# A change to a kernel

A Trainium2 kernel in raw Bass. Each change is traced through the code before it is run; then its result is given, and at the end why.

## The inputs

From the reference program:

~~~python
D_MODEL = 1024
BATCH = 1
SEQ = 1024
DEPTH = 2
DEC_BATCH = 8
DEC_SEQ = 1
PAST_LEN = 2048
PAGE_SIZE = 128
N_AB = (DEPTH + 1) // 2
N_C = DEPTH // 2
D_A = D_MODEL // 2
DK_A = 128
H_A = D_A // DK_A
DV_A = D_A // H_A
CHUNK_A = 64
D_B = D_MODEL // 2
HD_B = 64
H_B = D_B // HD_B
N_KV_B = 2
REP_B = H_B // N_KV_B
CMP_BLOCK = 32
CMP_STRIDE = 16
CMP_HIDDEN = 2 * HD_B
SEL_BLOCK = 64
N_SEL = 16
N_LOCAL = 2
WINDOW = 512
WIN_BLOCK = 128
QB_SEL = 64
D_C = D_MODEL
CHUNK_C = 128
G_C = 8
GC_DIM = D_C // G_C
D_FF = 4 * D_MODEL
A_COLS = 4 * D_A
KV_COLS = 2 * N_KV_B * HD_B
B_COLS = D_B + 3 * KV_COLS + 3 * H_B
AB_COLS = A_COLS + B_COLS
ATT_SCALE = HD_B ** -0.5
EPS = 1e-6
BIG = 1e6
kernel_name = "hgrn2_nsa_gmlp_hybrid_step"
_drawn_inputs = setup_inputs
def setup_inputs(seed: int = 0) -> dict:
    key = jax.random.key(seed)
    ks = jax.random.split(key, 32)
    nrm = lambda k, shape, scale: jax.random.normal(k, shape, jnp.float32) * scale
    n_pages = PAST_LEN // PAGE_SIZE
    n_pool = (DEC_BATCH * n_pages * 5) // 4
    w_buf = min(WINDOW, PAST_LEN)
    page_table = jax.random.permutation(ks[0], n_pool)[:DEC_BATCH * n_pages].reshape(DEC_BATCH, n_pages).astype(jnp.int32)
    return {
        "x_prompt": nrm(ks[1], (BATCH, SEQ, D_MODEL), 1.0),
        "x_sample": nrm(ks[2], (DEC_BATCH, DEC_SEQ, D_MODEL), 1.0),
        "cache_cmp_kv": nrm(ks[3], (N_AB, n_pool, PAGE_SIZE, 2, N_KV_B, HD_B), 1.0),
        "cache_sel_kv": nrm(ks[4], (N_AB, n_pool, PAGE_SIZE, 2, N_KV_B, HD_B), 1.0),
        "state_win_kv": nrm(ks[5], (N_AB, DEC_BATCH, w_buf, 2, N_KV_B, HD_B), 1.0),
        "state_hgrn": nrm(ks[6], (N_AB, DEC_BATCH, H_A, DK_A, DV_A), 0.5),
        "page_table": page_table,
        "norm_mix": 1.0 + nrm(ks[7], (DEPTH, D_MODEL), 0.1),
        "norm_ffn": 1.0 + nrm(ks[8], (DEPTH, D_MODEL), 0.1),
        "norm_final": 1.0 + nrm(ks[9], (D_MODEL,), 0.1),
        "w_in_ab": nrm(ks[10], (N_AB, D_MODEL, AB_COLS), D_MODEL ** -0.5),
        "w_out_ab": nrm(ks[11], (N_AB, D_A + D_B, D_MODEL), (D_A + D_B) ** -0.5),
        "hgrn_lower_bounds": nrm(ks[12], (N_AB, D_A), 0.5),
        "hgrn_norm": 1.0 + nrm(ks[13], (N_AB, DV_A), 0.1),
        "cmp_pe": nrm(ks[14], (N_AB, 2, CMP_BLOCK, HD_B), 0.1),
        "cmp_w1": nrm(ks[15], (N_AB, 2, CMP_BLOCK * HD_B, CMP_HIDDEN), (CMP_BLOCK * HD_B) ** -0.5),
        "cmp_w2": nrm(ks[16], (N_AB, 2, CMP_HIDDEN, HD_B), CMP_HIDDEN ** -0.5),
        "w_in_c": nrm(ks[17], (N_C, D_MODEL, 2 * D_C), D_MODEL ** -0.5),
        "ln_c_g": 1.0 + nrm(ks[18], (N_C, D_C), 0.1),
        "ln_c_b": nrm(ks[19], (N_C, D_C), 0.1),
        "w_s": nrm(ks[20], (N_C, G_C, CHUNK_C, CHUNK_C), CHUNK_C ** -0.5),
        "b_s": 1.0 + nrm(ks[21], (N_C, G_C, CHUNK_C), 0.1),
        "w_out_c": nrm(ks[22], (N_C, D_C, D_MODEL), D_C ** -0.5),
        "w_ffn1": nrm(ks[23], (DEPTH, D_MODEL, D_FF), D_MODEL ** -0.5),
        "w_ffn2": nrm(ks[24], (DEPTH, D_FF, D_MODEL), D_FF ** -0.5),
    }
def setup_inputs(seed=0):
    import zlib
    import numpy as np
    out = dict(_drawn_inputs(seed))
    spreads = {}
    factors = {}
    for name, (base, spread) in spreads.items():
        noise = np.random.default_rng([zlib.crc32(name.encode()), seed]).standard_normal(out[name].shape)
        drawn = base * np.exp(spread * noise) if base else spread * noise
        out[name] = __import__('jax').numpy.asarray(drawn.astype(out[name].dtype))
    for name, factor in factors.items():
        out[name] = (out[name] * factor).astype(out[name].dtype)
    return out
~~~

## The kernel

This version passes the check below. Parts that the changes do not touch are left out, as marked.

~~~python
from contextlib import ExitStack
import concourse.bass as bass
from concourse import mybir
F32 = mybir.dt.float32
F32R = mybir.dt.float32r
BF16 = mybir.dt.bfloat16
I32 = mybir.dt.int32
U8 = mybir.dt.uint8
ALU = mybir.AluOpType
ACT = mybir.ActivationFunctionType
AX = mybir.AxisListType
P = 128
D = 1024
SEQ = 1024
NB = 8
T = SEQ + NB
# ... lines 17 to 19 left out
NH = 4
HB = 8
PAST = 2048
WIN = 512
NCMP_P = 63
NCMP_S = 127
# ... lines 26 to 28 left out
UNIT = 1024
def build(nc, x_prompt, x_sample, cache_cmp, cache_sel, state_win, state_hgrn, page_table,
# ... lines 31 to 35 left out
    with ctx:
        A = KT * T * 4
        base = (nc.sbuf_base + 31) // 32 * 32
        R_H = base
        R_X = R_H + A
        R_W = R_X + 2 * A
        R_G = R_W + 2 * 4 * UNIT + 4 * 8 * UNIT
        R_C = R_G + 2 * A
        def at(name, off, shape, dt=F32):
            return nc.alloc_sbuf_tensor_at(name, shape, dt, offset=off)
# ... lines 46 to 55 left out
        def sem(name):
            return ctx.enter_context(nc.semaphore(name))
        psum = ctx.enter_context(nc.psum_tensor("psum", [P, 8, 512], F32))
# ... lines 59 to 70 left out
        lbound = const("lbound", [P, 2, NH])
# ... lines 72 to 133 left out
        dve_c = sem("dve_chain")
        act_c = sem("act_chain")
        s_out = sem("stores")
        chain = {"dve": 0, "act": 0}
        def link(eng, ins):
            s, k = (dve_c, "dve") if eng == "dve" else (act_c, "act")
            chain[k] += 1
            ins.then_inc(s, 1)
            return s, chain[k]
# ... lines 143 to 155 left out
        def sp_units(sp, first, sources, rows=8):
# ... lines 157 to 204 left out
        def t_product(pe, slot, bset, rhs, k0, kn, stride, c0, inc, tiles=None, release=None):
# ... lines 206 to 234 left out
        def n_product(pe, slot, bank, tile, inc, n_inc):
            lo, m = tile * P, (P if tile < NT else NB)
# ... lines 237 to 434 left out
        def last_tile(dve):
            for c in range(3):
                cols = slice(c * TC, (c + 1) * TC)
                ins = dve.tensor_tensor(ftmp[:, 1, cols], pset(1)[:, c, :], fscale[:, cols], ALU.mult)
                if c == 2:
                    ins.then_inc(f_res, 1)
# ... lines 441 to 446 left out
        def dve_ffn(dve, layer, first, behind=None):
# ... lines 448 to 450 left out
            def group(g, behind, thirdwise=False):
                for j in range(4):
# ... lines 453 to 455 left out
                    dve.tensor_tensor(alo[:, j, :], frel[:, j % 2, :], ahi[:, j, :].bitcast(F32),
                                      ALU.subtract).then_inc(f_act, 1)
                for n in range(8):
                    if n % 2 == 0:
                        dve.wait_ge(part_done, g * 4 + (part_base[layer] + n // 2 + 1))
                    else:
                        dve.wait_ge(unit_done, g * 8 + (first + 4 + n // 2 + 1))
# ... lines 463 to 469 left out
                    dve.tensor_tensor(hT[:, n, :], hT[:, n, :], ftmp[:, n % 2, :], ALU.add).then_inc(f_h, 1)
# ... lines 471 to 492 left out
        def sp_gmlp(sp):
# ... lines 494 to 497 left out
            sp.dma_start(lng[:, :], ln_c_g[0:1, :].to_broadcast([P, D])).then_inc(c_in, 16)
            sp.dma_start(lnb[:, :], ln_c_b[0:1, :].to_broadcast([P, D])).then_inc(c_in, 16)
# ... lines 500 to 569 left out
        def act_gmlp(act):
# ... lines 571 to 589 left out
            for k in range(KT):
                act.wait_ge(c_us, k + 1)
                act.activation(uT[:, k, :], uT[:, k, :], ACT.Gelu_apprx_tanh).then_inc(c_u, 1)
# ... lines 593 to 595 left out
            for g in range(8):
                act.wait_ge(c_y, g + 1)
                act.activation(xhi[:, g, :], uT[:, g, :], ACT.Copy).then_inc(c_hi, 1)
        def dve_gmlp(dve):
# ... lines 600 to 608 left out
            for t in range(NT + 1):
                m = P if t < NT else NB
                src = vC[:, t, :] if t < NT else vCs[:, :]
# ... lines 612 to 624 left out
            for t in range(NT + 1):
                m = P if t < NT else NB
                src = vC[:, t, :] if t < NT else vCs[:, :]
# ... lines 628 to 632 left out
                dve.tensor_tensor(src, src, lnb[0:m, :], ALU.add).then_inc(c_vn, 1)
# ... lines 634 to 653 left out
            for n in range(KT):
# ... lines 655 to 659 left out
                dve.tensor_tensor(thirds(hT[:, n, :]), thirds(hT[:, n, :]), pset(n % 2),
                                  ALU.add).then_inc(c_res, 1)
        H = NH * T * 4
# ... lines 663 to 665 left out
        qB = at("qB", R_G + 3 * H, [P, NH, T])
# ... lines 667 to 671 left out
        gateT = at("gateT", R_H + 19296, [56, T])
        wg_raw = at("wg_raw", R_H + 28512, [P, KT, 24])
# ... lines 674 to 679 stand in the diff
        att = at("att", R_H + 19296, [P, 4 * NT, 64])
        hS = at("hS", R_H + 19296, [P, 2, NH, P])
        kbT = at("kbT", R_H + 23392, [P, NH, P])
        hsq = at("hsq", R_H + 25440, [P, NH, P])
        on = at("on", R_H + 27488, [P, NH, P])
# ... lines 685 to 688 left out
        umask = at("umask", R_G + A + 12 * T, [P, 8, P])
        LEVELS = 7
        a_ps = sem("ab_scaled")
        a_ev = sem("ab_activated")
# ... lines 693 to 705 stand in the diff
        V_PAIR = {0: 0, 4: 256}
        AB_END = phases["ab_n"] + 10
        def sp_ab(sp):
# ... lines 709 to 715 left out
                             hT[:, 2 * x:2 * x + 2, :].rearrange("p k t -> p (k t)")).then_inc(s_spill, 16)
            sp_units(sp, phases["ab_t"] + 8, units[8:])
# ... lines 718 to 723 stand in the diff
                sp.wait_ge(a_v, 9 * (x + 2))
                cols = slice(256 * x, 256 * x + 256)
                sp.dma_start(kvs[0:SEQ, cols].rearrange("(i p) c -> p i c", p=P), kvst[:, :, :]).then_inc(a_st, 16)
                sp.dma_start(kvs[SEQ:T, cols], kvst_s[:, :]).then_inc(a_st, 16)
                dst = prompt[x][0, 0].rearrange("(i p) a g d -> p i (a g d)", p=P)
                sp.dma_start(dst, kvst[:, :, :] if x < 2 else kvst[:, 4:8, :]).then_inc(a_st, 16)
                if x < 2:
                    dst = sample[x][0].rearrange("b t a g d -> (b t) (a g d)")
                else:
                    dst = win_sample[0, :, WIN - 1].rearrange("b a g d -> b (a g d)")
                sp.dma_start(dst, kvst_s[:, :]).then_inc(a_st, 16)
        def pe_ab(pe):
            first = phases["ab_t"]
# ... lines 737 to 741 left out
            for u in range(2, 16):
                pe.wait_ge(w_ready, u + 1)
                pe.wait_ge(a_ps, u - 1)
                t_product(pe, u % 4, u % 2, (xhi, xlo), 0, KT, P, 0, unit_done)
            pe.wait_ge(a_wgs, 4)
            pe.wait_ge(a_ps, 15)
# ... lines 748 to 753 left out
            for pair in range(5):
# ... lines 755 to 758 left out
                for t in range(NT + 1):
# ... lines 760 to 762 left out
                    if n == 3:
                        pe.wait_ge(a_ps, 16)
# ... lines 765 to 774 left out
        def act_ab(act):
            act_spread(act, 0, qB[:, NH - 1, :])
            act.wait_ge(s_lb0, 1)
            act.activation(lbound[:, 0, :], lbound[:, 1, :], ACT.Exp).then_inc(s_lb, 1)
            for u in range(12):
                kind, j = u // 4, u % 4
                x = (qT, gT, fT)[kind][:, j, :]
                act.wait_ge(a_ps, u + 1)
                act.activation(x, x, (ACT.Silu, ACT.Silu, ACT.Sigmoid)[kind]).then_inc(a_ev, 1)
            act.wait_ge(a_g, 1)
            act.activation(thirds(gateT[:, :]), psum[0:56, 0:3, 0:TC], ACT.Copy).then_inc(a_gs, 1)
            act.wait_ge(a_g, 2)
            for t in range(NT + 1):
                m = P if t < NT else NB
                act.activation(gates[0:m, t, :], psum[0:m, 6, 24 * t:24 * t + 24], ACT.Sigmoid,
# ... lines 790 to 799 stand in the diff
                .then_inc(a_wgs, 1)
        def dve_bounds(dve):
            dve.wait_ge(s_lb, 1)
            s, v = link("dve", dve.reciprocal(lbound[:, 1, :], lbound[:, 0, :]))
            dve.wait_ge(s, v)
            s, v = link("dve", dve.tensor_tensor(lbound[:, 1, :], lbound[:, 0, :], lbound[:, 1, :], ALU.mult))
# ... lines 806 to 812 stand in the diff
            dve.wait_ge(n_R, 1)
            for u in range(16):
                kind, j = u // 4, u % 4
                dve.wait_ge(unit_done, u + 1)
                dst = thirds((qT, gT, fT, qB)[kind][:, j, :])
                r = thirds(qB[:, NH - 1, :])
                if kind < 3:
                    dve.tensor_tensor(dst, pset(u % 2), r, ALU.mult).then_inc(a_ps, 1)
                else:
                    dve.scalar_tensor_tensor(dst, pset(u % 2), 0.125, r, ALU.mult, ALU.mult).then_inc(a_ps, 1)
                if u == 1:
                    dve_masks(dve)
                if u == 2:
# ... lines 826 to 832 stand in the diff
                                  ALU.mult, ALU.add).then_inc(g_f0, 1)
            for pair in range(5):
                u = phases["ab_n"] + 2 * pair
                for t in range(NT + 1):
# ... lines 837 to 839 left out
                    src = psum[0:(P if t < NT else NB), n % 6, 0:256]
                    if t < NT:
                        dve.wait_ge(part_done, 8 * pair + t + 1)
                        dst = vH[:, t, V_PAIR[pair]:V_PAIR[pair] + 256] if pair in V_PAIR else kvst[:, t, :]
                    else:
                        dve.wait_ge(unit_done, u + 2)
                        dst = vHs[:, V_PAIR[pair]:V_PAIR[pair] + 256] if pair in V_PAIR else kvst_s[:, :]
                    m = P if t < NT else NB
                    dve.tensor_scalar(dst, src, rstd[0:m, 2, t:t + 1], None, ALU.mult).then_inc(a_v, 1)
# ... lines 849 to 896 left out
        def dve_masks(dve):
            dve.wait_ge(s_lm, LM_POOL)
            for b in range(2):
                r = slice(64 * b, 64 * b + 64)
                dve.tensor_copy(diag[r, :], ident[r, r]).then_inc(s_lm, 1)
                dve.tensor_copy(lmask[r, 1, :], umask[r, 0, r]).then_inc(s_lm, 1)
# ... lines 903 to 917 stand in the diff
        hbias = const("hbias", [P, 2])
# ... lines 919 to 922 left out
        cmpmask = const("cmpmask", [P, NT, NCMP_P], BF16)
        m_w = sem("cmp_weights_landed")
        m_kn = sem("new_rows_landed")
# ... lines 926 to 932 left out
        m_xp = sem("row_pairs_ready")
        m_h = sem("cmp_hidden_product")
        m_hg = sem("cmp_hidden_ready")
        m_o = sem("cmp_output_product")
# ... lines 937 to 943 stand in the diff
            return 4 if c == 0 else 8
        GROUPS_BEFORE = [sum(job_tiles(x) for x in range(c)) for c in range(NB + 2)]
        def half_groups(x):
            c, k = divmod(x, 2)
# ... lines 948 to 953 stand in the diff
            pool.memset(cmpmask[:, :, :], 0.0).then_inc(m_cm, 1)
            pool.wait_ge(m_cm, 1)
            pool.affine_select(out=cmpmask[:, :, :], in_=cmpmask[:, :, :], compare_op=ALU.is_ge, fill=NEG,
                               base=-31, pattern=[[P, NT], [-16, NCMP_P]], channel_multiplier=1)\
                .then_inc(m_cm, 1)
        def dve_index(dve):
# ... lines 960 to 962 left out
            for q in range(4):
                r = slice(32 * q, 32 * q + 32)
                dve.tensor_scalar(idx[r, :], v[r, :, q], 32.0, iotm[r, :], ALU.mult, ALU.add).then_inc(m_ix, 1)
# ... lines 966 to 971 left out
        def pages(eng, table, dst, b, tiles, sem_):
# ... lines 973 to 979 left out
        def gather(pool, table, dst, b, sem_):
            view = table.rearrange("n (m e) a g d -> (n m) (e a g d)", e=4)
            for i in range(4):
                pool.indirect_dma_start(out=dst[:, i, :], out_offset=None, in_=view,
                                        in_offset=bass.IndirectOffsetOnAxis(ap=idx[:, b * 4 + i:b * 4 + i + 1], axis=0))\
                    .then_inc(sem_, 16)
        def pool_mid(pool):
            def low(c):
                pool.wait_ge(g_hi, c + 1)
                t = slice(c * P, (c + 1) * P) if c < NT else slice(SEQ, T)
# ... lines 990 to 999 stand in the diff
            def place(l, j):
                n = 4 * l + j
                dve.wait_ge(g_mm, n + 1)
                src = psum[:, 5 + n % 2, :].rearrange("p (x t) -> p x t", x=8)
                dst = att[:, 8 * j:8 * j + 8, :]
                if l == 0:
                    i = dve.tensor_tensor(dst, src, diag[:, :].unsqueeze(1).to_broadcast([P, 8, 64]), ALU.mult)
# ... lines 1007 to 1037 left out
            def permute(c, half):
                dve.wait_ge(m_rows[half], 128 * c)
                dve.wait_ge(m_T, half_groups(2 * c - 1)[min(2 * half + 1, job_tiles(c - 1) // 2 - 1)][0] + 1)
                for e in range(2):
                    ins = dve.tensor_copy(
                        prow[:, 4 * half:4 * half + 4, :, :].rearrange("p m a (e d) -> p m a e d", e=2)[:, :, :, e, :],
                        rows[:, half, :, 256 * e:256 * e + 256].rearrange("p m (a d) -> p m a d", a=4))
                    if e == 0:
                        link("dve", ins)
                ins.then_inc(m_pr, 1)
            def outputs(c):
                dve.wait_ge(m_o, c + 1)
                if c == 0:
                    dve.tensor_copy(kcTp[:, :, :].rearrange("p g n -> p (g n)"), psum[:, 4, 0:2 * NCMP_P]).then_inc(m_oe, 1)
                    dve.tensor_copy(vcp[0:NCMP_P, :, :].rearrange("p g d -> p (g d)"), psum[0:NCMP_P, 4, P:2 * P])\
                        .then_inc(m_oe, 1)
# ... lines 1054 to 1059 stand in the diff
                if c == 0:
                    dve.tensor_copy(hS[:, 0, :, :], src).then_inc(g_S, 1)
# ... lines 1062 to 1064 left out
                for h in range(NH):
                    last = dve.scalar_tensor_tensor(hS[:, c % 2, h, :], hS[:, (c - 1) % 2, h, :],
                                                    fT[:, h, c * P:c * P + 1], src[:, h, :], ALU.mult, ALU.add)
# ... lines 1068 to 1075 left out
            def normed(c):
# ... lines 1077 to 1080 left out
                dve.tensor_tensor(on[:, :, :], psum[:, 7, :].rearrange("p (h e) -> p h e", h=NH),
                                  hss[:, 2, :].unsqueeze(2).to_broadcast([P, NH, P]), ALU.mult).then_inc(g_on, 1)
            dve.wait_ge(unit_done, AB_END)
            dve.wait_ge(g_f0, NH)
            for half in range(2):
                t = slice(512 * half, 512 if half == 0 else T)
                dve.tensor_scalar(kE[:, :, t], fT[:, :, t], -1.0, 1.0, ALU.mult, ALU.add).then_inc(g_k0, 1)
            dve.wait_ge(a_st, 64 * 3)
            dve.wait_ge(s_lm, LM_ALL)
            for l in range(LEVELS):
                if l == 5:
                    outputs(0)
# ... lines 1093 to 1098 stand in the diff
                    sample_state(3 * (l - 3))
                update(l, 1)
                if l in (3, 4, 5):
# ... lines 1102 to 1107 stand in the diff
            permute(3, 1)
            update(LEVELS, 1)
            dve.wait_ge(g_sstd, 1)
            s, v = link("dve", dve.reciprocal(oss[:, 2, :], oss[:, 2, :]))
            dve.wait_ge(s, v)
            s, v = link("dve", dve.tensor_tensor(oss[:, 0, :], oss[:, 0, :], oss[:, 2, :], ALU.mult))
# ... lines 1114 to 1119 stand in the diff
                    outputs((c + 1) // 2 + 1)
                    permute((c + 7) // 2, 0)
# ... lines 1122 to 1124 left out
                dve.wait_ge(g_sq, c + 1)
                dve.tensor_reduce(hss[:, 0, :], hsq[:, :, :], AX.X, ALU.add).then_inc(g_rd, 1)
# ... lines 1127 to 1139 stand in the diff
                c, k = divmod(x, 2)
                for gi, half, g in half_groups(x)[part]:
# ... lines 1142 to 1162 stand in the diff
                if c >= 1:
                    act.wait_ge(g_kv, c)
                act.activation(kbT[:, :, :].rearrange("p h t -> p (h t)"), psum[:, 5, :], ACT.Copy).then_inc(g_kev, 1)
            def high(c):
                act.wait_ge(g_y, c + 1)
                t = slice(c * P, (c + 1) * P)
                act.activation(xhi[:, 0:NH, t], gT[:, :, t], ACT.Copy).then_inc(g_hi, 1)
            def permute(c, half):
                if c == 0:
                    act.wait_ge(m_rowp, 32)
                else:
                    act.wait_ge(m_rows[half], 128 * c)
                    act.wait_ge(m_T, half_groups(2 * c - 1)[min(2 * half + 1, job_tiles(c - 1) // 2 - 1)][0] + 1)
                for e in range(2):
                    ins = act.activation(
# ... lines 1178 to 1181 left out
                ins.then_inc(m_pr, 1)
            def decayed(b):
                for h in range(NH):
                    ins = act.activation(hSs[:, b, h, :], hSs[:, b, h, :], ACT.Copy, scale=fT[:, h, SEQ + b:SEQ + b + 1])
                    if h < NH - 1:
                        link("act", ins)
                ins.then_inc(g_sp, 1)
            act.wait_ge(unit_done, AB_END)
# ... lines 1190 to 1201 stand in the diff
            for b in range(3):
                decayed(b)
            for l in range(2, LEVELS):
# ... lines 1205 to 1212 left out
                if l == 6:
# ... lines 1214 to 1217 left out
                    act.activation(hv[64:P, :, :, 64:P], av[64:P, :, :, :], ACT.Copy).then_inc(g_ha, 1)
                    act.activation(hv[0:64, :, :, 0:64], av[0:64, :, :, :], ACT.Copy).then_inc(g_ha, 1)
# ... lines 1220 to 1258 left out
            act.activation(xhi[:, 0:NH, SEQ:T], gT[:, :, SEQ:T], ACT.Copy).then_inc(g_hi, 1)
# ... lines 1260 to 1264 left out
        def pe_mid(pe):
# ... lines 1266 to 1289 left out
            def transposes(x, gi, half, g):
                c, k = divmod(x, 2)
                pe.wait_ge(m_pr, GROUPS_BEFORE[c] // 4 + half + 1)
                if gi >= 2:
                    pe.wait_ge(m_xp, gi - 1)
                for q in range(4):
                    last = pe.transpose(psum[:, gi % 2, q * P:(q + 1) * P], prow[:, 4 * half + q, 2 * k + g, :],
                                        ident[:, :])
# ... lines 1298 to 1314 stand in the diff
                        transposes(x + 1, *follow[q])
                    if between:
                        between(q)
            def outputs(c):
                n = NCMP_P if c == 0 else NCMP_S
                pe.wait_ge(m_hg, 2 * c + 2)
# ... lines 1321 to 1327 stand in the diff
                                      start=True, stop=True)
# ... lines 1329 to 1335 stand in the diff
                if b >= 1:
                    pe.wait_ge(g_sS, b)
                pe.matmul(psum[:, 7, :], ident[0:NB, b:b + 1].to_broadcast([NB, P]), vHs[:, :],
# ... lines 1339 to 1363 left out
            for gi, r, g in half_groups(0):
                transposes(0, gi, r, g)
# ... lines 1366 to 1372 stand in the diff
                b0 = 3 * (l - 3)
# ... lines 1374 to 1428 left out
        def sp_mid(sp):
# ... lines 1430 to 1436 left out
            for e in range(2):
                sp.dma_start(rows[:, 0, :, 256 * e:256 * e + 256],
                             kvs[0:SEQ, 0:256].rearrange("(m p e) c -> e p m c", p=P, e=2)[e]).then_inc(m_rowp, 16)
            sp.dma_start(pe_rows[:, :], cmp_pe[0].rearrange("k (j e) d -> (k j) (e d)", e=2)).then_inc(m_w, 16)
            sp.dma_start(w2c[:, :, :], cmp_w2[0].rearrange("k p d -> p k d")).then_inc(m_w, 16)
# ... lines 1442 to 1448 left out
            sp.wait_ge(s_out, stores[0])
# ... lines 1450 to 1455 stand in the diff
        kdup = at("kdup", R_G + 32768, [P, NT, 4, 2, 64])
        pbuf = at("pbuf", R_G + 32768, [P, 2, SEQ])
        ptb = at("ptb", R_G + 40960, [P, 2, SEQ])
        qhl = at("qhl", R_W, [P, 2, HB, P], F32R)
        ob = at("ob", R_H + 20480, [P, 2, 512])
        pc = at("pc", R_H + 24576, [P, HB, NCMP_P])
# ... lines 1462 to 1534 left out
        def act_keys(act):
            for n in range(8):
# ... lines 1537 to 1539 left out
                act.activation(kh[:, bg, c], psum[:, 5 + n % 2, :], ACT.Copy).then_inc(p_kd, 1)
# ... lines 1541 to 1548 left out
        def dve_keys_low(dve):
            for n in range(8):
                bg, half = n // 2, n % 2
                dve.wait_ge(p_kd, n + 1)
                c = slice(512 * half, 512 * half + 512)
                dve.tensor_tensor(kl[:, bg, c], psum[:, 5 + n % 2, :], kh[:, bg, c].bitcast(F32), ALU.subtract)\
                    .then_inc(p_kl, 1)
        def query_parts(i):
            parts = []
            for odd in range(2):
                r, o = slice(64 * odd, 64 * odd + 64), slice(64 - 64 * odd, 128 - 64 * odd)
                heads = qhl[:, i % 2, :, :].rearrange("p (j a) t -> p a j t", a=2)[:, odd, :, :]
# ... lines 1561 to 1566 stand in the diff
                act.activation(high, q, ACT.Copy).then_inc(p_qh, 1)
        def dve_queries(dve, i):
            dve.wait_ge(p_qh, 2 * i + 2)
            for q, high, low in query_parts(i):
                dve.tensor_tensor(low, q, high.bitcast(F32), ALU.subtract).then_inc(p_ql, 1)
        def pe_nsa(pe):
# ... lines 1573 to 1578 stand in the diff
                B = 2 * (k % 2)
                if k >= 2:
                    prev = SOFT[k - 2]
                    if jobs[prev][0] == "c":
                        pe.wait_ge(p_cs, jobs[prev][1] + 1)
# ... lines 1584 to 1589 stand in the diff
                    for h in range(HB):
                        r = slice(64 * (h % 2), 64 * (h % 2) + 64)
                        c0 = (h // 2) * NCMP_P
                        last = pe.matmul(psum[:, B + h % 2, c0:c0 + NCMP_P], qB[r, h // 2, i * P:i * P + P],
# ... lines 1594 to 1598 left out
                lo = 0 if kind == "s" else max(0, i - 4)
# ... lines 1600 to 1611 left out
                for b0 in range(0, nb, 4):
# ... lines 1613 to 1622 left out
                    if diag_:
                        c0 = (nb - 1 - b0) * P
# ... lines 1625 to 1655 left out
            def values(n):
# ... lines 1657 to 1670 left out
                else:
                    lo = 0 if kind == "s" else max(0, i - 4)
                    c0 = (128 if kind == "s" else 384) + 64 * (h // 4)
# ... lines 1674 to 1695 left out
        def act_nsa(act):
# ... lines 1697 to 1716 left out
            def evacuate(n):
                kind, i, h = jobs[n]
                if kind == "t":
                    act.wait_ge(p_T, banks_done(n))
                    act.activation(xhi[:, 4:8, i * P:(i + 1) * P],
                                   psum[:, 4 + first_bank[n] % 2, :].rearrange("p (u t) -> p u t", u=4),
                                   ACT.Copy).then_inc(p_ea, 1)
# ... lines 1724 to 1730 left out
                m = NCMP_P if kind == "c" else P
                for b0 in range(0, blocks(jobs[n]), 4):
                    u = first_bank[n] + b0 // 4
                    act.wait_ge(p_T, u + 1)
# ... lines 1735 to 1740 stand in the diff
                    evacuate(n)
                if c < len(SOFT):
# ... lines 1743 to 1750 left out
        def dve_nsa(dve):
            def maxima(n):
# ... lines 1753 to 1756 left out
                if kind == "c":
# ... lines 1758 to 1764 left out
                    dve.tensor_tensor(pc[:, :, :].rearrange("p (a j) n -> p a j n", a=2), s_,
                                      cst[:, 0, :].rearrange("p (a j) -> p a j", a=2).unsqueeze(3)
                                      .to_broadcast([P, 2, 4, NCMP_P]), ALU.subtract).then_inc(p_cs, 1)
# ... lines 1768 to 1774 left out
            def low_half(n):
                kind, i, h = jobs[n]
                dve.wait_ge(p_ea, banks_done(n))
                dve.tensor_tensor(xlo[:, 4:8, i * P:(i + 1) * P],
                                  psum[:, 4 + first_bank[n] % 2, :].rearrange("p (u t) -> p u t", u=4),
                                  xhi[:, 4:8, i * P:(i + 1) * P].bitcast(F32), ALU.subtract).then_inc(p_tl, 1)
            def combine(n):
# ... lines 1782 to 1785 left out
                if kind == "c":
# ... lines 1787 to 1799 left out
                    dve.tensor_tensor(out.rearrange("p (j a d) -> p a j d", j=4, a=2),
                                      psum[:, 6 + gq % 2, :].rearrange("p (j a d) -> p a j d", j=4, a=2),
                                      cst[:, 3, :].rearrange("p (a j) -> p a j", a=2).unsqueeze(3)
                                      .to_broadcast([P, 2, 4, 64]), ALU.mult).then_inc(p_cb, 1)
# ... lines 1804 to 1816 left out
                dve.tensor_tensor(out, out, otmp[:, :], ALU.add).then_inc(p_cb, 1)
# ... lines 1818 to 1991 left out
        def pe_sample_step(pe, x, bank):
            if x == 0:
# ... lines 1994 to 2000 stand in the diff
                for b in range(NB):
                    last = pe.transpose(psum[:, bank, b * R:(b + 1) * R],
                                        qe[:, 2 * b:2 * b + 2, :].rearrange("r g d -> r (g d)"), ident[0:R, 0:R])
            elif x == 3:
                pe.wait_ge(p_ea, step_done(2))
                for b in range(NB):
                    last = pe.matmul(psum[0:R, bank, 0:NCMP_S], qm[:, b, :], kcT_s[:, b, :], start=(b == 0),
# ... lines 2008 to 2015 left out
        def act_sample_step(act, x, bank):
            act.wait_ge(p_T, step_done(x))
            if x == 0:
                act.activation(qs[:, :], psum[0:NB, bank, :], ACT.Copy).then_inc(p_ea, 1)
            elif x == 1:
                act.activation(kn[:, :], psum[:, bank, 0:NB], ACT.Copy).then_inc(p_ea, 1)
            elif x == 2:
                act.activation(qm[:, :, :].rearrange("p b r -> p (b r)"), psum[:, bank, :], ACT.Copy).then_inc(p_ea, 1)
            elif x == 3:
                act.activation(pcs[:, :], psum[0:R, bank, 0:NCMP_S], ACT.Copy).then_inc(p_ea, 1)
            elif x == 4:
                act.wait_ge(sD, DVE_S["pgz"])
                act.activation(pg[:, 1:1 + NCMP_S], psum[0:R, bank, 0:NCMP_S], ACT.Copy).then_inc(p_ea, 1)
            else:
                act.activation(ptc[0:NCMP_S, :], psum[0:NCMP_S, bank, 0:R], ACT.Copy).then_inc(p_ea, 1)
# ... lines 2031 to 2036 left out
        def dve_sample_masks(dve):
            dve.wait_ge(s_m16, 3)
            dve.tensor_copy(gg[:, :].rearrange("r (a b) -> r a b", b=4),
                            m16[:, :].unsqueeze(2).to_broadcast([R, 16, 4])).then_inc(sD, 1)
# ... lines 2041 to 2048 left out
        def dve_expand_queries(dve):
            dve.wait_ge(s_qr, 32)
            dve.tensor_tensor(qe[:, :, :], qrow[:, :].unsqueeze(1).to_broadcast([R, 16, 64]),
                              m16[:, :].unsqueeze(2).to_broadcast([R, 16, 64]), ALU.mult).then_inc(sD, 1)
# ... lines 2053 to 2082 left out
        def pe_sample(pe):
# ... lines 2084 to 2211 left out
            for g in range(2):
                for r in range(4):
                    a, z = slice(64 * g, 64 * g + 64), 64 * (r % 2)
                    c0 = (r // 2) * NB
# ... lines 2216 to 2220 left out
            pe.wait_ge(sD, DVE_S["lo"])
# ... lines 2222 to 2474 left out
        def dve_last(dve):
            dve.wait_ge(y_gr, 16)
            for s in range(NT + 1):
# ... lines 2478 to 2482 left out
                dst = ytok[:, t, :] if t < NT else ytok_s[:, :]
# ... lines 2484 to 2671 left out
~~~

## The check

Each version is built for the chip and then run in the instruction-level simulator with its race detector on. The run must end, and the outputs must be finite and agree with the reference within bounds. A version can fail by a data race, a semaphore race, a deadlock, NaN or inf, wrong values, a read of memory that it has not written, or a refusal by the build. The simulator fills memory that was never written with NaN and refuses most reads of bytes that still belong to an earlier tile.

## Change 1, to the kernel above

~~~diff
--- before.py
+++ after.py
@@ -674,6 +674,7 @@
         wgs = at("wgs", R_H + 29280, [P, KT, 56], F32R)
         fold = at("fold", R_H + 31072, [56, 24])
         kvs = nc.dram_tensor("kv_scratch", [T, 768], F32, kind="Internal").ap()
+        q_spill = nc.dram_tensor("q_spill", [P, NH * T], F32, kind="Internal").ap()
         kE = at("kE", R_X, [P, NH, T])
         hatt = at("hatt", R_X + A, [P, NH, T])
         hSs = at("hSs", R_X + A, [P, NB, NH, P])
@@ -693,13 +694,11 @@
         a_v = sem("ab_token_evacuated")
         a_st = sem("kv_stored")
         a_wg = sem("gate_weights_landed")
-        a_wgh = sem("gate_weights_high")
         a_wgs = sem("gate_weights_split")
         a_g = sem("gates_product")
         a_gs = sem("gates_ready")
         s_lb = sem("lower_bound_exp")
         s_lb0 = sem("lower_bound_shifted")
-        s_lbr = sem("lower_bound_ready")
         s_lm = sem("level_masks")
         T_COLS = [0, 3 * 512, 512, 4 * 512]
         N_COLS = [1024, 2560, 2816, 3072, 1280]
@@ -718,6 +717,8 @@
             sp.wait_ge(s_spill, 16 * 4)
             sp.dma_start(wg_raw[:, :, :], wcols(w, 3328, 24)).then_inc(a_wg, 16)
             sp_units(sp, phases["ab_n"], [wcols(w, N_COLS[j // 2] + P * (j % 2), P) for j in range(10)])
+            sp.wait_ge(a_ps, 16)
+            sp.dma_start(q_spill, qB[:, :, :].rearrange("p h t -> p (h t)")).then_inc(q_mv, 16)
             prompt = [cmp_prompt, sel_prompt, win_prompt]
             sample = [cmp_sample, sel_sample]
             for x in range(3):
@@ -790,10 +791,10 @@
                                scale=rstd[0:m, 2, t:t + 1]).then_inc(a_gs, 1)
         def dve_gate_weights(dve):
             dve.wait_ge(a_wg, 16)
-            dve.memset(fold[:, :], 0.0).then_inc(a_wgh, 1)
+            link("dve", dve.memset(fold[:, :], 0.0))
             dve.tensor_copy(wgs[:, :, 24:32], zeroc[:, 0:1].unsqueeze(2).to_broadcast([P, KT, 8])).then_inc(a_wgs, 1)
-            dve.tensor_copy(wgs[:, :, 0:24], wg_raw[:, :, :]).then_inc(a_wgh, 1)
-            dve.wait_ge(a_wgh, 2)
+            s, v = link("dve", dve.tensor_copy(wgs[:, :, 0:24], wg_raw[:, :, :]))
+            dve.wait_ge(s, v)
             dve.tensor_copy(fold[0:24, :], ident[0:24, 0:24]).then_inc(a_wgs, 1)
             dve.tensor_copy(fold[32:56, :], ident[32:56, 32:56]).then_inc(a_wgs, 1)
             dve.tensor_tensor(wgs[:, :, 32:56], wg_raw[:, :, :], wgs[:, :, 0:24].bitcast(F32), ALU.subtract)\
@@ -806,7 +807,7 @@
             dve.wait_ge(s, v)
             s, v = link("dve", dve.tensor_tensor(lbound[:, 0, :], lbound[:, 1, :], lbound[:, 1, :], ALU.subtract))
             dve.wait_ge(s, v)
-            dve.tensor_scalar(lbound[:, 1, :], lbound[:, 0, :], -1.0, 1.0, ALU.mult, ALU.add).then_inc(s_lbr, 1)
+            link("dve", dve.tensor_scalar(lbound[:, 1, :], lbound[:, 0, :], -1.0, 1.0, ALU.mult, ALU.add))
         def dve_ab(dve):
             small_lb = small[:, 5 * KT + 1:5 * KT + 1 + NH]
             dve.tensor_tensor(lbound[:, 1, :], small_lb, small_lb, ALU.subtract).then_inc(s_lb0, 1)
@@ -826,7 +827,7 @@
                     dve_bounds(dve)
                 if u == 10:
                     dve_gate_weights(dve)
-            dve.wait_ge(s_lbr, 1)
+            dve.wait_ge(dve_c, chain["dve"])
             dve.wait_ge(a_ev, 12)
             for h in range(NH):
                 dve.tensor_scalar(fT[:, h, :], fT[:, h, :], lbound[:, 1, h:h + 1], lbound[:, 0, h:h + 1],
@@ -903,15 +904,17 @@
                 for l in range(2, LEVELS):
                     dve.tensor_tensor(lmask[r, l, :], umask[r, l - 1, r], umask[r, l - 2, r], ALU.subtract)\
                         .then_inc(s_lm, 1)
-        xp = at("xp", R_X + H, [P, 4, SEQ])
+        xp = [at("xp0", R_G + 3 * H, [P, 3, 8, 2, 64]), at("xp1", R_X + H, [P, 3, 8, 2, 64])]
+        wab = [at("wab0", R_G + 3 * H + 12288, [P, 8, P]), at("wab1", R_X + H + 12288, [P, 8, P])]
         w1c = at("w1c", R_X + A + H, [P, 2, 16, P])
         rows = at("rows", R_W, [P, 2, 4, 512])
         prow = at("prow", R_W + 16384, [P, NT, 4, P])
         kcT_s = at("kcT_s", R_W + 32768, [P, NB, NCMP_S])
         vcs = at("vcs", R_W + 36864, [P, NB, P])
-        hid = at("hid", R_H + 29536, [P, 2, 2 * NCMP_S])
+        hid = at("hid", R_H + 29536, [P, 2, 2, 128])
         w2c = at("w2c", R_H + 31584, [P, 2, 64])
         pe_rows = at("pe_rows", R_H + 32096, [32, P])
+        p2s = at("p2s", R_H + 32096, [P, 2, 64])
         kvnew = at("kvnew", R_H + 12288, [NB, 768])
         kcTp = const("kcTp", [P, 2, NCMP_P])
         vcp = const("vcp", [P, 2, 64])
@@ -937,7 +940,9 @@
         m_oe = sem("cmp_output_ready")
         m_pe = sem("pe_transposed")
         m_pv = sem("pe_ready")
-        m_be = sem("cmp_bias_ready")
+        m_df = sem("cmp_operands_made")
+        m_hp = sem("cmp_hidden_joined")
+        q_mv = sem("prompt_queries_moved")
         m_cm = sem("cmp_mask")
         HALVES = 2 * (NB + 1)
         def job_tiles(c):
@@ -948,6 +953,21 @@
             n = job_tiles(c) // 2
             first = GROUPS_BEFORE[c] + k * n
             return [(first + r, r // 2, r % 2) for r in range(n)]
+        MADE_ONCE = 4
+        def made(x):
+            return MADE_ONCE + 2 * (half_groups(x)[-1][0] + 1)
+        def pairs_of(x):
+            return 33 if x < 2 else 64
+        def differences(eng, x):
+            c, k = divmod(x, 2)
+            even, odd, diff = xp[k][:, 0, :, :, :], xp[k][:, 1, :, :, :], xp[k][:, 2, :, :, :]
+            for gi, h, g in half_groups(x):
+                eng.wait_ge(m_xp, gi + 1)
+                lo, hi = (0, 31) if h == 0 else (31, 63)
+                eng.tensor_tensor(diff[:, :, g, lo:hi], even[:, :, g, lo + 1:hi + 1], odd[:, :, g, lo:hi], ALU.subtract)                    .then_inc(m_df, 1)
+                eng.wait_ge(m_df, MADE_ONCE + 2 * gi + 1)
+                m = slice(32 * h, 32 * h + (33 if c == 0 else 32))
+                eng.tensor_tensor(even[:, :, g, m], even[:, :, g, m], odd[:, :, g, m], ALU.subtract).then_inc(m_df, 1)
         def pool_index(pool):
             pool.iota(iot[:, :], pattern=[[0, 1]], base=0, channel_multiplier=1,
                       allow_small_or_imprecise_dtypes=True).then_inc(m_io, 1)
@@ -990,10 +1010,21 @@
                 pool.tensor_tensor(xlo[:, 0:NH, t], gT[:, :, t], xhi[:, 0:NH, t].bitcast(F32), ALU.subtract)\
                     .then_inc(g_lo, 1)
             pool.wait_ge(unit_done, AB_END)
+            pool.wait_ge(q_mv, 16)
+            for k in range(2):
+                pool.memset(xp[k][:, 2, :, :, :], 0.0).then_inc(m_df, 1)
+            pool.wait_ge(m_w, 48)
+            for k in range(2):
+                pool.tensor_tensor(wab[k][:, :, :], w1c[:, k, 0:8, :], w1c[:, k, 8:16, :], ALU.add).then_inc(m_df, 1)
+            pool.wait_ge(m_pv, 4)
+            pool.wait_ge(m_df, MADE_ONCE)
+            for x in range(5):
+                differences(pool, x)
             pool.wait_ge(g_sst, 16)
             pool.wait_ge(g_so, 1)
             hv = hatt[:, :, 0:SEQ].rearrange("p h (c t) -> p c h t", t=P)
             pool.memset(hv[:, :, :, 0:64], 0.0).then_inc(g_z, 1)
+            differences(pool, 5)
             for c in range(NT + 1):
                 low(c)
         def dve_mid(dve):
@@ -1054,6 +1085,22 @@
                 else:
                     dve.tensor_copy(kcT_s[:, c - 1, :], psum[:, 4, 0:NCMP_S]).then_inc(m_oe, 1)
                     dve.tensor_copy(vcs[0:NCMP_S, c - 1, :], psum[0:NCMP_S, 4, P:2 * P]).then_inc(m_oe, 1)
+            def joined(x):
+                c, k = divmod(x, 2)
+                n = pairs_of(x)
+                dve.wait_ge(m_h, x + 1)
+                if c >= 1:
+                    dve.wait_ge(m_o, c)
+                both = psum[:, 2 + k, 256:384].rearrange("p (g m) -> p g m", g=2)[:, :, 0:n]
+                s, v = link("dve", dve.tensor_copy(p2s[:, :, 0:n], both))
+                dve.wait_ge(s, v)
+                for z in range(2):
+                    own_ = psum[:, 2 + k, 128 * z:128 * z + 128].rearrange("p (g m) -> p g m", g=2)[:, :, 0:n]
+                    dst = hid[:, k, :, :].rearrange("p g (m z) -> p z g m", z=2)[:, z, :, 0:min(n, 64)]
+                    ins = dve.tensor_tensor(dst, own_, p2s[:, :, 0:n], ALU.add)
+                    if z == 0:
+                        link("dve", ins)
+                ins.then_inc(m_hp, 1)
             def state(c):
                 dve.wait_ge(g_kv, c + 1)
                 src = psum[:, 6, :].rearrange("p (h e) -> p h e", h=NH)
@@ -1093,6 +1140,8 @@
                 place(l, 0)
                 place(l, 1)
                 update(l, 0)
+                if l >= 3:
+                    joined(l - 3)
                 place(l, 2)
                 place(l, 3)
                 if l in (3, 4, 5):
@@ -1102,6 +1151,7 @@
                     sample_state(3 * (l - 3) + 1)
                     if l < 5:
                         sample_state(3 * (l - 3) + 2)
+            joined(4)
             outputs(1)
             permute(3, 0)
             update(LEVELS, 0)
@@ -1114,6 +1164,9 @@
             dve.wait_ge(s, v)
             dve.scalar_tensor_tensor(gT[:, :, SEQ:T], oss[:, 0, :].rearrange("p (h b) -> p h b", h=NH), hgain,
                                      gT[:, :, SEQ:T], ALU.mult, ALU.mult).then_inc(g_ys, 1)
+            dve.wait_ge(m_df, made(5))
+            differences(dve, 6)
+            joined(5)
             for c in range(NT):
                 odd = c % 2 == 1
                 if odd:
@@ -1127,13 +1180,22 @@
                 if odd:
                     permute((c + 7) // 2, 1)
                 normed(c)
+                differences(dve, 7 + c)
+                joined(6 + c)
             gated(NT - 1)
+            differences(dve, 15)
+            joined(14)
             outputs(6)
             permute(NB, 0)
             permute(NB, 1)
+            differences(dve, 16)
+            joined(15)
             dve_keys(dve)
+            differences(dve, 17)
+            joined(16)
             outputs(7)
             dve_keys_low(dve)
+            joined(17)
             outputs(8)
         def act_mid(act):
             def pairs(x, part=slice(0, 4)):
@@ -1142,21 +1204,17 @@
                     act.wait_ge(m_T, gi + 1)
                     if c >= 1:
                         act.wait_ge(m_h, x - 1)
-                    act.activation(xp[:, 2 * k + g, :].rearrange("p (e n) -> p e n", e=8)[:, :, 64 * half:64 * half + 64],
-                                   psum[:, gi % 2, :].rearrange("p (n e) -> p e n", e=8), ACT.Copy)\
+                    act.activation(xp[k][:, 0:2, :, g, 32 * half:32 * half + 32],
+                                   psum[:, gi % 2, :].rearrange("p (m z e) -> p z e m", z=2, e=8), ACT.Copy)\
                         .then_inc(m_xp, 1)
             def gelu(x):
                 c, k = divmod(x, 2)
                 n = NCMP_P if c == 0 else NCMP_S
-                act.wait_ge(m_h, x + 1)
+                act.wait_ge(m_hp, x + 1)
                 if c == 0:
-                    act.activation(hbias[:, k:k + 1], psum[:, 2 + k, 64:65], ACT.Copy).then_inc(m_be, 1)
-                    act.wait_ge(m_be, k + 1)
-                    src = psum[:, 2 + k, 0:130].rearrange("p (g n) -> p g n", g=2)[:, :, 0:n]
-                else:
-                    act.wait_ge(m_o, c)
-                    src = psum[:, 2 + k, 0:2 * n].rearrange("p (g n) -> p g n", g=2)
-                act.activation(hid[:, k, 0:2 * n].rearrange("p (g n) -> p g n", g=2), src, ACT.Gelu_apprx_tanh,
+                    s, v = link("act", act.activation(hbias[:, k:k + 1], hid[:, k, 0, 64:65], ACT.Copy))
+                    act.wait_ge(s, v)
+                act.activation(hid[:, k, :, 0:n], hid[:, k, :, 0:n], ACT.Gelu_apprx_tanh,
                                bias=hbias[:, k:k + 1]).then_inc(m_hg, 1)
             def keys(c):
                 act.wait_ge(g_kT, c + 1)
@@ -1190,12 +1248,13 @@
             act.dma_start(w1c[:, :, :, :], cmp_w1[0].rearrange("k (j p) h -> p k j h", p=P)).then_inc(m_w, 16)
             act.dma_start(hSs[:, :, :, :], state_hgrn[0].rearrange("b h d e -> d b h e")).then_inc(g_sin, 16)
             permute(0, 0)
+            act.wait_ge(q_mv, 16)
             pairs(0)
             act.wait_ge(m_pe, 1)
             for k in range(2):
                 for s in range(2):
-                    act.activation(xp[:, 2 * k:2 * k + 2, :].rearrange("p g (e n) -> p g e n", e=8)[:, :, :, 64 + s],
-                                   psum[:, 4, 16 * k + 8 * s:16 * k + 8 * s + 8].unsqueeze(1).to_broadcast([P, 2, 8]),
+                    act.activation(xp[k][:, s, :, :, 32],
+                                   psum[:, 4, 16 * k + 8 * s:16 * k + 8 * s + 8].unsqueeze(2).to_broadcast([P, 8, 2]),
                                    ACT.Copy).then_inc(m_pv, 1)
             act.wait_ge(g_sin, 16)
             act.wait_ge(g_f0, NH)
@@ -1298,17 +1357,23 @@
                 last.then_inc(m_T, 1)
             def half(x, between=None):
                 c, k = divmod(x, 2)
-                n = NCMP_P + 2 if c == 0 else NCMP_S
+                n = pairs_of(x)
                 follow = half_groups(x + 1) if x + 1 < HALVES else []
                 pe.wait_ge(m_xp, half_groups(x)[-1][0] + 1)
-                if c >= 1:
-                    pe.wait_ge(m_hg, x - 1)
-                xv = xp[:, 2 * k:2 * k + 2, :].rearrange("p g (e n) -> p g e n", e=8)
-                o = psum[:, 2 + k, 0:2 * n].rearrange("p (g n) -> p g n", g=2)
+                if c == 0:
+                    pe.wait_ge(m_df, made(x))
+                else:
+                    pe.wait_ge(m_hp, x - 1)
+                terms = ((256, wab[k], 0, 1), (0, w1c[:, k, :, :], 0, 0), (128, w1c[:, k, :, :], 8, 2))
                 for q in range(4):
-                    for j in range(4 * q, 4 * q + 4):
-                        s = j // 8
-                        last = pe.matmul(o, w1c[:, k, j, :], xv[:, :, j % 8, s:s + n], start=(j == 0), stop=(j == 15))
+                    for i in range(6 * q, 6 * q + 6):
+                        c0, weights, first, operand = terms[i // 8]
+                        j = i % 8
+                        if i == 8:
+                            pe.wait_ge(m_df, made(x))
+                        o = psum[:, 2 + k, c0:c0 + 128].rearrange("p (g m) -> p g m", g=2)[:, :, 0:n]
+                        last = pe.matmul(o, weights[:, first + j, :], xp[k][:, operand, j, :, 0:n],
+                                         start=(j == 0), stop=(j == 7))
                     if q == 3:
                         last.then_inc(m_h, 1)
                     if q < len(follow):
@@ -1321,7 +1386,7 @@
                 if c >= 1:
                     pe.wait_ge(m_oe, 2 * c)
                 for g in range(2):
-                    hk = hid[:, 0, g * n:(g + 1) * n]
+                    hk = hid[:, 0, g, 0:n]
                     if c == 0:
                         for r in range(2):
                             pe.matmul(psum[64 * r:64 * r + 64, 4, g * n:(g + 1) * n], w2c[:, 0, :], hk,
@@ -1329,7 +1394,7 @@
                     else:
                         pe.matmul(psum[64 * g:64 * g + 64, 4, 0:n], w2c[:, 0, :], hk, start=True, stop=True)
                 for g in range(2):
-                    last = pe.matmul(psum[0:n, 4, P + 64 * g:P + 64 * g + 64], hid[:, 1, g * n:(g + 1) * n],
+                    last = pe.matmul(psum[0:n, 4, P + 64 * g:P + 64 * g + 64], hid[:, 1, g, 0:n],
                                      w2c[:, 1, :], start=True, stop=True)
                 last.then_inc(m_o, 1)
             def spread(b):
@@ -1366,7 +1431,6 @@
             pe.wait_ge(m_w, 48)
             pe.transpose(psum[:, 4, 0:32], pe_rows[:, :], ident[0:32, 0:32]).then_inc(m_pe, 1)
             level(2)
-            pe.wait_ge(m_pv, 4)
             half(0)
             for l in (3, 4, 5):
                 level(l)
@@ -1450,6 +1514,11 @@
             sp.wait_ge(g_o, NT)
             sp.dma_start(kvp[:, :, :], kvs[0:SEQ, 256:768].rearrange("(i p) c -> p i c", p=P)).then_inc(p_kv, 16)
             sp.dma_start(kvnew[:, :], kvs[SEQ:T, :]).then_inc(m_kn, 16)
+            q_back = q_spill.rearrange("p (h t) -> p h t", h=NH)
+            sp.wait_ge(q_mv, 16)
+            sp.wait_ge(m_h, 17)
+            sp.dma_start(qB[:, :, 0:2 * P], q_back[:, :, 0:2 * P]).then_inc(q_mv, 16)
+            sp.dma_start(qB[:, :, 2 * P:T], q_back[:, :, 2 * P:T]).then_inc(m_kn, 16)
         kh = at("kh", R_G, [P, 4, SEQ], F32R)
         kl = at("kl", R_W + 16384, [P, 4, SEQ], F32R)
         kvp = at("kvp", R_G + 16384, [P, NT, 512])
@@ -1561,6 +1630,8 @@
                 parts.append((qB[r, :, i * P:(i + 1) * P], heads[r, :, :], heads[o, :, :]))
             return parts
         def act_queries(act, i):
+            if i == 2:
+                act.wait_ge(m_kn, 32)
             if i >= 2:
                 act.wait_ge(p_qk, soft_no[job_no[("w", i - 2, HB - heads_of(i - 2))]] + 1)
             for q, high, low in query_parts(i):
@@ -1573,6 +1644,7 @@
             pe.wait_ge(m_oe, 2)
             pe.wait_ge(p_kl, 8)
             pe.wait_ge(m_cm, 2)
+            pe.wait_ge(q_mv, 32)
             def scores(n):
                 kind, i, h = jobs[n]
                 k = soft_no[n]
@@ -1584,6 +1656,8 @@
                     else:
                         pe.wait_ge(p_p, k - 1)
                 if kind == "c":
+                    if i == 2:
+                        pe.wait_ge(m_kn, 32)
                     for odd in range(2):
                         pe.matmul(psum[:, B + odd, 0:4 * NCMP_P].rearrange("p (h n) -> p h n", h=4), identb[:, :],
                                   cmpmask[:, i:i + 1, :].to_broadcast([P, 4, NCMP_P]), start=True, stop=True)
@@ -1735,6 +1809,7 @@
                     w = min(4, blocks(jobs[n]) - b0) * P
                     act.activation(ptb[0:m, k % 2, b0 * P:b0 * P + w], psum[0:m, 4 + u % 2, 0:w], ACT.Copy)\
                         .then_inc(p_ea, 1)
+            act.wait_ge(q_mv, 32)
             act_queries(act, 0)
             for c in range(CYCLES):
                 for n in riders(c):
@@ -1994,7 +2069,6 @@
                 for u in range(4):
                     last = pe.transpose(psum[0:NB, bank, u * P:(u + 1) * P], qB[:, u, SEQ:T], ident[:, :])
             elif x == 1:
-                pe.wait_ge(m_kn, 16)
                 last = pe.transpose(psum[:, bank, 0:NB], kvnew[:, 256:384], ident[0:NB, 0:NB])
             elif x == 2:
                 pe.wait_ge(sD, DVE_S["qe"])
~~~

### Trace

**Step 1. Inventory of the diff.**
- `q_spill`: DRAM, 4128 floats per partition.
- `a_wgh`, `s_lbr` and `m_be` removed. The `dve_c`/`act_c` chains replace them.
- SP stores `qB` after `a_ps` 16 and increments `q_mv`.
- `xp` becomes `xp0` in qB's bytes and `xp1` at R_X+H. `wab` is added, `hid` becomes [P,2,2,128], and `p2s` lies on `pe_rows`.
- New semaphores: `m_df`, `m_hp`, `q_mv`.
- `differences` runs on Pool for x=0..5 and on DVE for x=6..17.
- `joined` on DVE reads PSUM banks 2 and 3.
- `pairs`, `gelu`, the bias writes and PE `half`/`outputs` are re-indexed. PE's `m_pv` wait is removed.
- SP reloads `qB` in two parts, on `q_mv` and `m_kn`. Waits for 32 are added, and the `m_kn` 16 wait is removed.

**Step 2. Space.** H = 4·1032·4 = 16512 and A = 2H. `xp0` takes 3·8·2·64·4 = 12288 and `wab0` takes 4096, together 16384 ≤ 16512, inside qB. `xp1` and `wab1` end at R_X+H+16384, below `hatt` at R_X+2H. `hid` takes 2048: 29536+2048 = 31584, exactly `w2c`. `w2c` ends at 32096, where `p2s` takes 512. `ptb` ends at R_G+49152, below qB at R_G+49536. No printed live ranges collide.

**Step 3. Is the algebra right?** With E_m and O_m the even and odd blocks, `terms` computes both = (W0+W1)·O, then W0·(E−O), then W1·(E_{m+1}−O_m). Adding `both` gives W0·E+W1·O and W0·O+W1·E_{m+1}, which are windows 2m and 2m+1. `pairs` unpacks `(m z e)` with m=32 per bank, so block 2m+z lands at `[z, e, g, m]`. The values agree.

**Step 4. Edges of `differences`.** For h=0, diff[0:31] uses even[1:32] and odd[0:31]; then even[0:32] is overwritten. For h=1, diff[31:63] uses even[32:64] and odd[31:63], so the overwritten even[31] is not needed. For c=0 the slice is 0:33 and includes the positional column 32. PE reads 33 columns there; diff[31:33] is zero from the memset. For c≥1 it reads 64, with diff[63] zero. No unwritten column is read. The bias is window 64 = even output 32, which is `hid[:, k, 0, 64:65]`. Prompt windows 0..62 need odd outputs only to m=30.

**Step 5. Counts on `m_df`.** Two memsets and two adds give 4. Groups: x=0 has 0,1; x=1 has 2,3; x=2 has 4..7; x=5 has 16..19; x=17 has 64..67. `made(0)`=8, `made(5)`=44. At x=6, gi=20, DVE waits for 4+40+1=45 after having waited for 44, so Pool's and DVE's increments are ordered. Each inner wait equals the total issued so far, so no different increment can meet it. The in-place overwrite of `even` follows the wait on the diff instruction.

**Step 6. Overwriting qB.** SP waits `a_ps` 16, which is unit u=15, the last writer of `qB[:, 3, :]`. The first writers of `xp0`, Pool and ACT, hold: `pool.wait_ge(q_mv, 16)` and `act.wait_ge(q_mv, 16)` before `pairs(0)`. The `xp1` bytes belonged to the operands of the ab products, released by `unit_done` AB_END.

**Step 7. Positional columns.** With PE's `pe.wait_ge(m_pv, 4)` gone, who orders them? Pool waits `m_pv` 4 before any `differences`, and `half(0)` waits `made(0)`. The same chain orders ACT's read of bank 4 ahead of `outputs(0)`.

**Step 8. PSUM.** The three terms in bank 2+k run one after another. A later start clears bits over the bank, but the Trainium skill's PSUM page says data stays, and no finished term accumulates again. The bank is reused after `pe.wait_ge(m_hp, x - 1)`, i.e. after `joined(x-2)`. `own_` is the only PSUM input of the DVE add.

**Step 9. `p2s` and `hid`.** `pe_rows` is transposed before `half(0)`, so `m_h` 1 frees `p2s`. The next `joined` copies into `p2s` after the previous z=1 add read it, on the same engine. Is that an unordered overwrite? The VectorE page says a following op does not start before the pipe empties; and here DVE passes waits between one `joined` and the next that cover the earlier add, such as the inner `m_df` wait of a `differences` between them. The copy-to-add dependency does have a wait. `hid` is guarded by `m_o` c against `outputs(c-1)`, and ACT's use by `m_hp`.

**Step 10. Can the new DVE waits close a cycle?** `joined(2)` at l=5 needs `m_o` 1, hence gelu(1), hence `joined(1)` at l=4: done. `joined(4)` needs PE outputs(1), which waits `m_oe` 2, made at l=5. In the loop, c=2: `joined(8)` needs `m_o` 4, whose product waits `m_oe` 6, made by `outputs(2)` at c=1. The last trip for a sample: `joined(16)` needs `m_o` 8 and `m_oe` 14, given by `outputs(6)`. For the loop's `differences(8)`, `permute(4, ·)` precedes it at c=1. None of these closes.

**Step 11. ACT order.** gelu(x) now follows `differences(x+1)` on DVE for x≥5, so all of `pairs(x+1)` must precede gelu(x) on ACT. Likewise gelu(17) must not precede `act_keys`, as `joined(17)` follows `dve_keys_low`. ACT's deciding lines are left out. The printed placement of joined(16) before and joined(17) after the low keys fits key work overlapping half 17. Pool's `differences(4)` before `g_z` likewise depends on unseen lines. No cycle is shown.

**Step 12. Reload.** `m_h` 17 is half(16), the last use of `xp0` and `wab0`. `q_mv` 16 orders the DRAM read after the store. Tiles 0 and 1 wait `q_mv` 32 on both PE and ACT. From tile 2 both wait `m_kn` 32, which needs both DMAs. With `m_kn` 16 removed, sample steps are covered if they ride after tile 2's scores. That schedule is left out.

**Step 13. Chains.** `dve_c` waits use the full count at trace time; `fold` and `lbound` are covered. `a_wgs` still totals 4.

**Step 14. Weighing.** No printed line shows a fault. The riskiest access is `xp0` over the live queries, closed by `q_mv` 16 before and `sp.wait_ge(m_h, 17)` after. What remains is a possible hang from ACT's unseen order, or an early sample step reading `qB` or `kvnew`. The forecast is a pass.

Verdict before the run: it passes the check (chance of passing: 79 in 100).

### Result

The version passed the check. It also gave the right result on a Trainium2 chip.

## Why change 1 passed

A near version failed with a semaphore race:

~~~text
SemaphoreRace: DVE (I-5611) increments semaphore 216:cmp_operands_made from 44 to 45 and is not ordered after Pool (I-2628)'s wait for it >= 37, which can be met by Pool (I-2626) (incremented it to 37) and also by this update: on hardware the wait may pass after either.
~~~

From that version to this one:

~~~diff
--- before.py
+++ after.py
@@ -1165,4 +1165,5 @@
             dve.scalar_tensor_tensor(gT[:, :, SEQ:T], oss[:, 0, :].rearrange("p (h b) -> p h b", h=NH), hgain,
                                      gT[:, :, SEQ:T], ALU.mult, ALU.mult).then_inc(g_ys, 1)
+            dve.wait_ge(m_df, made(5))
             differences(dve, 6)
             joined(5)
~~~

`m_df` is counted by two engines. Pool runs `differences` for x = 0 to 5, DVE from x = 6. Inside, each group waits on its own running count: `eng.wait_ge(m_df, MADE_ONCE + 2 * gi + 1)`. Group 16 is the first of x = 5, so Pool waits there for 4 + 32 + 1 = 37. DVE's first increment, group 20, is the 45th.

The near version lacks only `dve.wait_ge(m_df, made(5))`. DVE was then held before that increment by waits such as `m_xp`, none of which shows that Pool has passed its wait for 37 or made the increments which that wait counts. The message says so: DVE's step from 44 to 45 "is not ordered after" Pool's wait for at least 37, which that update could also meet. A DVE increment counted in place of Pool's own would let Pool overwrite `even` before its difference was finished.

`made(5)` is 4 + 2·20 = 44. That count needs all of Pool's increments, and the last of them stands behind every Pool wait in `differences`. So DVE cannot add the 45th until Pool is through. The rule is that an increment able to meet another engine's wait must be ordered after that wait or after the increments it counted; the message shows the breach, and the counts come from the code.

The trace in hindsight. The forecast was right, and step 5 decided it: its 44 and 45 recount correctly and name the closing wait. Its later reason, "Each inner wait equals the total issued so far, so no different increment can meet it", is not enough alone: the near version had the same inner waits, and the message shows a different increment able to meet one. Step 9 is false where it says "a following op does not start before the pipe empties": the VectorE page adds that a next op that is not held starts earlier. The `p2s` reuse still passed. Step 6's "belonged to the operands of the ab products" rested on left-out lines, as did ACT's order in step 11 and the sample steps in step 12. The simulator run settles that ACT's order does not hang there and that no early read of `qB` or `kvnew` was found. The chip run gave the right result as well.

To carry over. When work that counts on one semaphore is split between two engines, check that the second engine's first increment is ordered after the first engine's waits or after the increments they counted, as a wait for the first engine's final total ensures, not merely that each wait equals the running count.
